# A change to a kernel

A Trainium2 kernel in Tile. Each change is traced through the code before it is run; then its result is given, and at the end why.

## The inputs

From the reference program:

~~~python
D_MODEL = 1024
BATCH = 1
SEQ = 512
DEPTH = 1
CTX_LEN = 256
GRID_W = 64
W_R = 1280
H_R = 5
BW = W_R // H_R
LRU_C = 8.0
CONV_R = 4
CONV_R_LEFT = 2
W_G = 1024
H_G = 8
GC = W_G // H_G
CHUNK = 128
D_FF = 2816
N_MOD = 6
EPS = 1e-6
OFF_RX = 0
OFF_RG = OFF_RX + W_R
OFF_U = OFF_RG + W_R
OFF_V = OFF_U + W_G
OFF_GR = OFF_V + W_G
OFF_GG = OFF_GR + D_MODEL
N_IN = OFF_GG + D_MODEL
kernel_name = "hybrid_rglru_gmlp_convffn_diffusion_block"
_first_inputs = setup_inputs
_narrow_inputs = setup_inputs
~~~

The reference program's inputs, by name, type and shape:

~~~text
x: float32 [1, 512, 1024]
c: float32 [1, 1024]
ctx: float32 [1, 256, 1024]
c_ctx: float32 [1024]
w_mod: float32 [1, 1024, 6144]
b_mod: float32 [1, 6144]
g_norm1: float32 [1, 1024]
w_in: float32 [1, 1024, 6656]
conv_w: float32 [1, 4, 1280]
conv_b: float32 [1, 1280]
lru_lam: float32 [1, 2, 1280]
lru_wa: float32 [1, 2, 5, 256, 256]
lru_ba: float32 [1, 2, 1280]
lru_wx: float32 [1, 2, 5, 256, 256]
lru_bx: float32 [1, 2, 1280]
g_v: float32 [1, 1024]
w_s: float32 [1, 8, 128, 128]
b_s: float32 [1, 128, 8]
w_pr: float32 [1, 1280, 1024]
w_pg: float32 [1, 1024, 1024]
w_out: float32 [1, 1024, 1024]
g_norm2: float32 [1, 1024]
w_up: float32 [1, 1024, 5632]
ffn_conv_w: float32 [1, 3, 3, 2816]
ffn_conv_b: float32 [1, 2816]
w_down: float32 [1, 2816, 1024]
g_final: float32 [1024]
~~~

## The kernel

This version passes the check below. Parts that the changes do not touch are left out, as marked.

~~~python
from contextlib import ExitStack
from itertools import count
import numpy as np
import concourse.bass as bass
import concourse.tile as tile
from concourse import mybir
from concourse.masks import make_identity
from concourse._compat import with_exitstack
F32 = mybir.dt.float32
F32R = mybir.dt.float32r
AF = mybir.ActivationFunctionType
ALU = mybir.AluOpType
PSUM = bass.MemoryType.PSUM
P = 128
D = 1024
T = 512
TC = 256
TT = T + TC
KD = D // P
W_R = 1280
NR = W_R // P
NH = 5
NG = 8
D_FF = 2816
NF = D_FF // P
GRID_W = 64
ROWS = T // GRID_W
EPS = 1e-6
BLK = 1024
NFIRST = 2
GR_AT = {4: (2, 3), 5: (4, 5, 6, 7)}
LEAD = 1
WARM = 24
CTX_AT = 3
STAGES = ((0, 12), (12, 22))
_cols = {}
_n = 0
for _name, _w in (
    ("bmod", 48), ("g1", 8), ("g2", 8), ("convw", 40), ("convb", 10),
    ("lam", 20), ("ba", 20), ("bx", 20), ("gv", 8), ("ffw", NF * 9), ("ffb", NF),
):
    _cols[_name] = _n
    _n += _w
NS = _n
class Weights:
    def __init__(self, tc, raw, hl, ahead):
        self.tc, nc = tc, tc.nc
        self.nc, self.raw, self.hl, self.ahead = nc, raw, hl, ahead
        self.boost = 0
        self.behind = self.last = None
        self.chain = None
        self.units = []
        self.blocks = []
        self.loaded = 0
        self.split = 0
        self.taken = 0
        self.tiles = {}
    def queued(self, dma):
        if self.chain is not None:
            if self.last is not None:
                self.chain(dma, self.last)
            self.last = dma
    def add(self, src, sizes, on_pool=False, extra=False):
        u = len(self.units)
        self.units.append((src, sum(sizes)))
        at = 0
        for n in sizes:
            self.blocks.append((u, at, n, on_pool, extra))
            at += n
    def load(self, u):
        while self.loaded <= u:
            src, n = self.units[self.loaded]
            t = self.raw.tile([P, 2 * BLK], F32, tag="raw", name=f"raw{self.loaded}")
            self.queued(self.nc.sync.dma_start(t[:, :n], src))
            self.tiles[self.loaded] = t
            self.loaded += 1
        return self.tiles[u]
    def prepare(self, upto):
        nc = self.nc
        while self.split <= min(upto, len(self.blocks) - 1):
            u, at, n, on_pool, extra = self.blocks[self.split]
            r = self.load(u)[:, at : at + n]
            hl = self.extra if extra else self.hl
            h = hl.tile([P, n], F32R, tag="wh", name=f"wh{self.split}")
            l = hl.tile([P, n], F32R, tag="wl", name=f"wl{self.split}")
            cast = nc.scalar.copy(h[:, :n], r)
            if self.behind is not None:
                self.behind(cast)
            eng = nc.gpsimd if on_pool else nc.vector
            eng.tensor_tensor(l[:, :n], r, h[:, :n].bitcast(F32), op=ALU.subtract)
            self.tiles["b", self.split] = (h, l)
            self.split += 1
    def take(self, ahead=None):
        i = self.taken
        self.taken += 1
        with self.tc.high_priority(offset=self.boost):
            self.prepare(i + (self.ahead if ahead is None else ahead))
        return self.tiles.pop(("b", i))
@with_exitstack
def hybrid_block(ctx: ExitStack, tc: tile.TileContext, a: dict, out: bass.AP):
    nc = tc.nc
    def pool(name, bufs=1, side="left"):
        return tc.tile_pool(name=name, bufs=bufs, side=side, reuse_waits="tile")
    def opened(name, bufs=1, side="left"):
        stack = ExitStack()
        return stack, stack.enter_context(pool(name, bufs, side))
# ... lines 107 to 109 left out
    ps = ctx.enter_context(tc.tile_pool(name="ps", bufs=6, space=PSUM))
    psx = ctx.enter_context(tc.tile_pool(name="psx", bufs=1, space=PSUM))
    auxs = count()
    def after(ins, other):
        tc.add_manual_dep(ins.ins, other.ins.name,
                          mybir.DependencyInfo(mybir.DependencyClass.NoSync, mybir.DependencyReason.DATA), reason="order")
        return ins
    def mm_tile(name):
        return ps.tile([P, T], F32, tag="mm", name=name)
    def aux_tile(name, slot=None):
        slot = next(auxs) % 2 if slot is None else slot
        return psx.tile([P, T], F32, tag=f"aux{slot}", name=name)
    def mm3(o, wh, wl, xh, xl, first, last):
        nc.tensor.matmul(o, wh, xh, start=first, stop=False)
        nc.tensor.matmul(o, wh, xl, start=False, stop=False)
        nc.tensor.matmul(o, wl, xh, start=False, stop=last)
    W = Weights(tc, wraw, whl, ahead=2)
    FW = (4 + NFIRST) * P
    for k in range(2):
        W.add(a["w_first"][0][:, k * FW : (k + 1) * FW], [FW], extra=True)
    for i in range(1, 4):
        W.add(a["w_first"][i], [FW] * 2, extra=True)
    def add_tiles(name, j, n=BLK, **kw):
        W.add(a[name][j], [n, n], **kw)
    for h in range(1, NH + 1):
# ... lines 135 to 143 left out
    for i in range(4):
        add_tiles("w_v", i)
    for i in range(5):
        add_tiles("w_pr", i)
    for jp in range(4):
        add_tiles("w_u", jp)
    for jp in range(4):
        add_tiles("w_gg", jp)
        add_tiles("w_pg", jp)
    for i in range(4):
        add_tiles("w_out", i)
    for i0, i1 in STAGES:
        for i in range(i0, i1):
            add_tiles("w_up", i, on_pool=i <= 1, extra=i == 0)
        for hf in range(2):
            for i in range(i0 // 2, i1 // 2):
                W.add(a["w_down"][hf, i], [BLK])
    sm = glob.tile([P, NS], F32, name="sm")
    def col(name, i, n=1):
        o = _cols[name] + i
        return sm[:, o : o + n]
    ident = glob.tile([P, P], F32, name="ident")
    make_identity(nc, ident)
    ones = glob.tile([P, P], F32, name="ones")
    nc.gpsimd.memset(ones, 1.0)
    cbx = glob.tile([P, D], F32, name="cbx")
    sc = glob.tile([P, KD], F32, name="sc")
    eps = glob.tile([P, 1], F32, name="eps")
    nc.gpsimd.memset(eps, EPS)
    inverse, roots = {}, {}
    def rstd_of(p, ss, tag, n=1, bias=None):
        r = p.tile([P, n], F32, tag=f"{tag}r", name=f"{tag}r", bufs=2)
        roots[tag] = nc.scalar.activation(r, ss, AF.Sqrt, scale=1.0 / D, bias=eps if bias is None else bias)
        inverse[tag] = nc.vector.reciprocal(r, r)
        return r
    def spread_rows(o, r, n):
        for t in range(n):
            mm = nc.tensor.matmul(o[:, t * P : (t + 1) * P], r[:, t : t + 1].to_broadcast([P, P]), ident,
                                  start=True, stop=True)
        return mm
    hxp, hx_pool = opened("hx")
    hxh = hx_pool.tile([P, KD, T], F32R, name="hxh")
    hxl = hx_pool.tile([P, KD, T], F32R, name="hxl")
    rxp, rx_pool = opened("rx", side="right")
    hch = rx_pool.tile([P, KD, TC], F32R, name="hch")
    hcl = rx_pool.tile([P, KD, TC], F32R, name="hcl")
    exp, W.extra = opened("whl1", bufs=KD, side="right")
    rx_ps, rg_ps = {}, {}
    with pool("pro", side="right") as pro:
        crow = pro.tile([2 * KD, P], F32, name="crow")
        W.chain = after
        W.queued(nc.sync.dma_start(crow, a["c_row"]))
        wms = {}
        def load_mod(k):
            wms[k] = pro.tile([P, 2, KD, P], F32, tag="wm", name=f"wm{k}", bufs=3)
            W.queued(nc.sync.dma_start(wms[k].rearrange("p s k c -> p (s k c)"), a["w_mod01"][k]))
        xin = pro.tile([P, KD, T], F32, name="xin")
        cin = pro.tile([P, KD, TC], F32, name="cin")
# ... lines 202 to 209 left out
        sig = pro.tile([2 * KD, P], F32, name="sig")
        nc.scalar.activation(sig, crow, AF.Sigmoid)
        rooted = nc.scalar.activation(pro.tile([2 * KD, 1], F32, name="root"), sig[:, 0:1], AF.Sqrt)
        nc.vector.tensor_tensor(sig, sig, crow, op=ALU.mult)
        c32 = pro.tile([P, KD, 32], F32, name="c32")
        nc.gpsimd.memset(c32, 0.0)
        warm = mm_tile("warm")
        ahead = None
        psc = mm_tile("psc")
        for n in range(WARM):
            if n == WARM // 4:
                ahead = after(nc.tensor.transpose(psc[:, : 2 * KD], sig, ident[: 2 * KD, : 2 * KD]), ahead)
            mm = nc.tensor.matmul(warm[:, :P], ident, ones, start=True, stop=True)
            ahead = after(mm, ahead) if ahead else mm
        nc.vector.tensor_copy(c32[:, :, 0:2], psc[:, : 2 * KD].rearrange("p (n k) -> p k n", n=2))
        copied = nc.vector.tensor_copy(sc, psc[:, :KD])
        sel = pro.tile([P, 2, 2], F32, name="sel")
        quarters = ident.rearrange("p (s h c) -> p s h c", s=2, h=2)
        nc.gpsimd.tensor_tensor(sel, quarters[:, :, 0, 0:2], quarters[:, :, 1, 0:2], op=ALU.add)
        bm1 = pro.tile([P, KD, 2], F32, name="bm1")
        mss = {}
        def mod_cols(k, behind):
            pm = aux_tile(f"pm{k}", 1)
            for kk in range(KD // 2):
                for s in range(2):
                    for h in range(2):
                        at = 64 * s + 32 * h
                        mm = nc.tensor.matmul(pm[at : at + 32, :P], c32[:, 4 * h + kk, :], wms[k][:, s, 4 * h + kk, :],
                                              start=kk == 0, stop=kk == KD // 2 - 1, tile_position=(0, at))
                        if kk == 0 and s == 0 and h == 0:
                            after(mm, behind)
            rows = pro.tile([P, P], F32, tag="mrow", name=f"mrow{k}", bufs=2)
            nc.scalar.copy(rows, pm[:, :P])
            nc.tensor.matmul(pm[:, P : P + 4], rows, sel.rearrange("p s n -> p (s n)"), start=True, stop=True)
            ms = mss[k] = pro.tile([P, 2, 2], F32, tag="ms", name=f"ms{k}", bufs=KD)
            nc.vector.tensor_tensor(ms, pm[:, P : P + 4].rearrange("p (s n) -> p n s", s=2),
                                    bm1[:, k].unsqueeze(1).to_broadcast([P, 2, 2]), op=ALU.add)
            nc.vector.tensor_scalar(ms[:, :, 1], ms[:, :, 1], col("g1", k), None, op0=ALU.mult)
        rb = pro.tile([P, TT], F32, name="rb")
        ones1 = ones[:, 0:1]
        def norm_sums(name, x, r0, n, gate=lambda ins, k: ins):
            sqs = pro.tile([P, r0], F32, name=f"sqs{name}")
            gate(nc.scalar.activation(sqs, x[:, 0, :], AF.Square), 0)
            for k in range(1, KD):
                q = pro.tile([P, T], F32, tag="sq", name=f"sq{name}{k}", bufs=3)[:, :r0]
                gate(nc.scalar.activation(q, x[:, k, :], AF.Square), k)
                add = nc.vector.tensor_tensor(sqs, sqs, q, op=ALU.add)
                if name == "x" and k == 1:
                    after(add, copied)
            pss = aux_tile(f"pss{name}", 0)
            for t in range(n):
                mm = nc.tensor.matmul(pss[:, t : t + 1], sqs[:, t * P : (t + 1) * P], ones1, start=True, stop=True)
            r = rstd_of(pro, pss[:, :n], f"n1{name}", n)
            prb = aux_tile(f"rb{name}", 0)[:, :r0]
            return prb, spread_rows(prb, r, n), mm
        prb, _, summed = norm_sums("x", xin, T, T // P, lambda ins, j: after(ins, rooted))
        hxs = [roots["n1x"]]
        W.behind = lambda cast: after(cast, hxs[-1])
        turned = inverse["n1x"]
        after(nc.vector.tensor_copy(bm1[:, :, 0], col("bmod", 0, KD)), turned)
        after(nc.vector.tensor_scalar(bm1[:, :, 1], col("bmod", KD, KD), 1.0, None, op0=ALU.add), turned)
        mod_cols(0, summed)
        gr_ps = {j: mm_tile(f"gr{j}") for j in range(NFIRST)}
        for j in range(2):
            rx_ps[j] = mm_tile(f"rx{j}")
            rg_ps[j] = mm_tile(f"rg{j}")
        starts = {}
        def products(k, wh, wl, outs):
            xs = ((hxh[:, k, :], hxl[:, k, :]), (hch[:, k, :], hcl[:, k, :]))
            for o, j, n in outs:
                c = slice(j * P, (j + 1) * P)
                for m, (w, x) in enumerate(((wh, xs[n][0]), (wh, xs[n][1]), (wl, xs[n][0]))):
                    first, last = k == 0 and m == 0, k == KD - 1 and m == 2
                    mm = nc.tensor.matmul(o, w[:, c], x, start=first and (n == 0 or j == 0), stop=last and (n == 0 or j == 1))
                    if (first or last) and n:
                        if j:
                            after(mm, shared)
                        shared = mm
                        if first and not j:
                            starts["c"] = mm
            return mm
        OUTS = [(rx_ps[j], j, 0) for j in range(2)] + [(rg_ps[j], 2 + j, 0) for j in range(2)]
        OUTS += [(gr_ps[j], 4 + j, 0) for j in range(NFIRST)]
        PARTS = ((xin, TC, TT, hxh, hxl), (cin, 0, TC, hch, hcl))
        def mod_h(k, n, spread=None):
            src, lo, hi, dh, dl = PARTS[n]
            x, sh = src[:, k, :], mss[k][:, n, 0:1]
            nc.vector.scalar_tensor_tensor(x, x, mss[k][:, n, 1:2], rb[:, lo:hi] if spread is None else spread,
                                           op0=ALU.mult, op1=ALU.mult)
            act = nc.scalar.activation(dh[:, k, :], x, AF.Identity, bias=sh)
            if n == 0:
                hxs.append(act)
            nc.vector.scalar_tensor_tensor(dl[:, k, :], x, sh, dh[:, k, :].bitcast(F32), op0=ALU.add, op1=ALU.subtract)
# ... lines 303 to 305 left out
        blks, ready = [], 0
        for k in range(KD):
# ... lines 308 to 317 left out
            if k == 0:
                W.queued(nc.sync.dma_start(cin.rearrange("p k t -> p (k t)"), a["ctx"]))
            mm = products(k, *blks[k], OUTS[:1])
            if k + 1 < KD:
                mod_cols(k + 1, mm)
                mod_h(k + 1, 0)
            last = products(k, *blks[k], OUTS[1:])
            if k == CTX_AT + 1:
                cprb, _, _ = norm_sums("c", cin, TC, TC // P, lambda ins, j: after(ins, hxs[CTX_AT + 1 + j // 4]))
                normed = nc.scalar.copy(rb[:, :TC], cprb)
            if k > CTX_AT + 1:
                for _ in range(3):
                    if ready < KD:
                        mod_h(ready, 1)
                        ready += 1
        rxc = aux_tile("rxc", 0)
        COUTS = [(rxc[:, j * TC : (j + 1) * TC], j, 1) for j in range(2)]
        for k in range(KD):
            products(k, *blks[k], COUTS)
        after(starts["c"], last)
        for j in range(2):
            rx_ps[j] = (rx_ps[j], COUTS[j][0])
        W.prepare(KD + 1)
        W.chain = W.behind = None
    exp.close()
    W.boost = 1000
    amp, am_pool = opened("am")
    am = am_pool.tile([P, KD, T], F32, name="am")
    for j, pg in gr_ps.items():
        gated = nc.scalar.activation(am[:, j, :], pg, AF.Sigmoid)
    with pool("cb") as cp:
        cs = cp.tile([P, D], F32, name="cs")
# ... lines 350 to 352 left out
    yr = yr_pool.tile([P, NR, T], F32, name="yr")
    def gemm(o, blk, xh, xl, nk=KD):
        wh, wl = blk
        for k in range(nk):
            c = slice(k * P, (k + 1) * P)
            mm3(o, wh[:, c], wl[:, c], xh[:, k, :], xl[:, k, :], k == 0, k == nk - 1)
    lam = col("lam", 0, 20)
    nsp8 = glob.tile([P, 20], F32, name="nsp8")
    sp4 = glob.tile([P, 20], F32, name="sp4")
    with pool("lamp") as lp:
        z = lp.tile([P, 20], F32, name="z")
        s = lp.tile([P, 20], F32, name="s")
        s2 = lp.tile([P, 20], F32, name="s2")
        q = lp.tile([P, 20], F32, name="q")
        after(nc.vector.scalar_tensor_tensor(z, lam, -1.0, lam, op0=ALU.mult, op1=ALU.max), inverse["n1c"])
        after(nc.scalar.activation(z, z, AF.Exp, scale=-1.0), gated)
# ... lines 369 to 380 left out
    lru = rxp.enter_context(pool("lru", side="right"))
    PADW = 2 + TC + 2 + T + 1
    CW = PADW - 3
    XO = TC + 2
    pads = []
    for i in range(2):
        t = lru.tile([P, PADW], F32, name=f"pad{i}")
# ... lines 388 to 392 left out
    def rx_head(h):
        if h > 0:
            for jj in range(2):
                j = 2 * h + jj
                blk = W.take()
                rx_ps[j] = (mm_tile(f"rx{j}"), mm_tile(f"rxc{j}")[:, :TC])
                gemm(rx_ps[j][0], blk, hxh, hxl)
                gemm(rx_ps[j][1], blk, hch, hcl)
        xr[h] = lru.tile([P, 2, TT], F32, tag="xr", name=f"xr{h}", bufs=2)
        xrh[h] = lru.tile([P, 2, TT], F32R, tag="xrh", name=f"xrh{h}")
        xrl[h] = lru.tile([P, 2, TT], F32R, tag="xrl", name=f"xrl{h}")
        for jj in range(2):
            j = 2 * h + jj
            px, pc = rx_ps.pop(j)
            pad = pads[jj]
            nc.scalar.copy(pad[:, 2 : 2 + TC], pc)
            nc.scalar.copy(pad[:, 4 + TC : 4 + TC + T], px)
            acc = lru.tile([P, CW], F32, tag="cacc", name=f"cacc{j}", bufs=1)
            nc.vector.tensor_scalar(acc, pad[:, 0:CW], col("convw", 4 * j), col("convb", j),
                                    op0=ALU.mult, op1=ALU.add)
            for k in (1, 2):
                nc.vector.scalar_tensor_tensor(acc, pad[:, k : k + CW], col("convw", 4 * j + k), acc,
                                               op0=ALU.mult, op1=ALU.add)
            for lo, n, at in ((0, TC, 0), (XO, T, TC)):
                nc.vector.scalar_tensor_tensor(xr[h][:, jj, at : at + n], pad[:, lo + 3 : lo + 3 + n],
                                               col("convw", 4 * j + 3), acc[:, lo : lo + n],
                                               op0=ALU.mult, op1=ALU.add)
            nc.scalar.copy(xrh[h][:, jj, :], xr[h][:, jj, :])
            nc.vector.tensor_tensor(xrl[h][:, jj, :], xr[h][:, jj, :], xrh[h][:, jj, :].bitcast(F32),
                                    op=ALU.subtract)
    def rg_head(h):
        for jj in range(2):
            j = 2 * h + jj
            if h > 0:
                rg_ps[j] = mm_tile(f"rg{j}")
                gemm(rg_ps[j], W.take(), hxh, hxl)
            rgs[j] = lru.tile([P, T], F32, tag="rg", name=f"rgs{j}", bufs=3)
            nc.scalar.activation(rgs[j], rg_ps.pop(j), AF.Gelu_apprx_tanh)
    def gates_head(h):
        r, i, av = {}, {}, {}
        for d in range(2):
            wh, wl = W.take()
            for jj in range(2):
# ... lines 436 to 438 left out
                r[u] = lru.tile([P, TT], F32, tag="r", name=f"r{h}{u}", bufs=4)
                i[u] = lru.tile([P, TT], F32, tag="i", name=f"i{h}{u}", bufs=4)
# ... lines 441 to 451 left out
        for u in range(4):
            ci = 10 * (u // 2) + 2 * h + u % 2
            av[u] = lru.tile([P, TT], F32, tag="a", name=f"a{h}{u}", bufs=4)
# ... lines 455 to 475 left out
    def merge_gate(j):
        pg = mm_tile(f"gr{j}")
        gemm(pg, W.take(), hxh, hxl)
        nc.scalar.activation(am[:, j, :], pg, AF.Sigmoid)
# ... lines 480 to 489 left out
    rxp.close()
    late = ctx.enter_context(pool("late", side="right"))
    m5 = late.tile([P, D], F32, name="m5")
    nc.gpsimd.dma_start(m5, a["rows"][0])
    mcol = late.tile([P, 3, KD], F32, name="mcol")
    vp, v_pool = opened("v", side="right")
    vg = v_pool.tile([P, 4, D], F32, name="vg")
    yhp, yh_pool = opened("yrhl", side="right")
    yrh = yh_pool.tile([P, NR, T], F32R, name="yrh")
    yrl = yh_pool.tile([P, NR, T], F32R, name="yrl")
    for hf in range(2):
        pv = [mm_tile(f"v{hf}{t}") for t in range(4)]
        for kb in range(4):
            wh, wl = W.take()
            for t in range(4):
                for q in range(2):
# ... lines 506 to 510 left out
    for j in range(0, NR, 2):
        nc.scalar.copy(yrh[:, j : j + 2, :], yr[:, j : j + 2, :])
        nc.vector.tensor_tensor(yrl[:, j : j + 2, :], yr[:, j : j + 2, :], yrh[:, j : j + 2, :].bitcast(F32),
                                op=ALU.subtract)
    yrp.close()
    mop, mo_pool = opened("mod")
    for t in range(4):
        junk = mo_pool.tile([P, D], F32, tag="junk", name=f"vj{t}")
        ss = mo_pool.tile([P, 1], F32, tag="vss", name=f"vss{t}", bufs=2)
        nc.scalar.activation(junk, vg[:, t, :], AF.Square, accum_out=ss)
        r = rstd_of(mo_pool, ss, "nv")
        nc.vector.tensor_scalar(vg[:, t, :], vg[:, t, :], r, None, op0=ALU.mult)
    macc = []
    def mod_step(n, k, p):
        wm = p.tile([P, D], F32, tag="wmod", name=f"wmod{n}{k}", bufs=2)
        nc.gpsimd.dma_start(wm, a["w_mod25"][n - 2, k])
        if n < 5:
            m = mcol[:, n - 2, k : k + 1]
            nc.vector.scalar_tensor_tensor(wm, wm, 1.0, cbx, op0=ALU.mult, op1=ALU.mult, accum_out=m)
            if k == KD - 1:
                m = mcol[:, n - 2, :]
                nc.vector.tensor_tensor(m, m, col("bmod", 8 * n, KD), op=ALU.add)
                if n == 4:
                    nc.vector.scalar_tensor_tensor(m, m, 1.0, col("g2", 0, KD), op0=ALU.add, op1=ALU.mult)
        elif k == 0:
            macc.append(late.tile([P, D], F32, name="macc"))
            nc.vector.tensor_scalar(macc[0], wm, sc[:, k : k + 1], None, op0=ALU.mult)
        else:
            nc.vector.scalar_tensor_tensor(macc[0], wm, sc[:, k : k + 1], macc[0], op0=ALU.mult, op1=ALU.add)
    def mod_rows5():
        for hf in range(2):
            c = slice(hf * T, (hf + 1) * T)
            pb = aux_tile(f"mb{hf}")
            nc.tensor.matmul(pb, ones, macc[0][:, c], start=True, stop=True)
            nc.vector.tensor_tensor(m5[:, c], m5[:, c], pb, op=ALU.add)
# ... lines 546 to 560 left out
    mgh = mg_pool.tile([P, KD, T], F32R, name="mgh")
    mgl = mg_pool.tile([P, KD, T], F32R, name="mgl")
    ygp, yg_pool = opened("yg", side="right")
    ygh = yg_pool.tile([P, KD, T], F32R, name="ygh")
    ygl = yg_pool.tile([P, KD, T], F32R, name="ygl")
    with pool("sp") as sp:
        wst = sp.tile([P, NG, P], F32, name="wst")
        nc.gpsimd.dma_start(wst, a["w_st"])
        bsb = sp.tile([P, NG, P], F32, name="bsb")
        nc.gpsimd.dma_start(bsb, a["b_sb"])
        for j in range(NG):
            pu = mm_tile(f"u{j}")
            gemm(pu, W.take(), hxh, hxl)
            ug = sp.tile([P, T], F32, tag="ug", name=f"ug{j}", bufs=2)
            nc.scalar.activation(ug, pu, AF.Gelu_apprx_tanh)
            pz = mm_tile(f"s{j}")
            for n in range(4):
                nc.tensor.matmul(pz[:, n * P : (n + 1) * P], vg[:, n, j * P : (j + 1) * P], wst[:, j, :],
                                 start=True, stop=True)
            s = sp.tile([P, 4, P], F32, tag="s", name=f"s{j}s", bufs=2)
            for n in range(4):
                nc.vector.scalar_tensor_tensor(s[:, n, :], pz[:, n * P : (n + 1) * P], col("gv", j), bsb[:, j, :],
                                               op0=ALU.mult, op1=ALU.add)
            nc.vector.tensor_tensor(ug, ug, s.rearrange("p n c -> p (n c)"), op=ALU.mult)
            nc.scalar.copy(ygh[:, j, :], ug)
            nc.vector.tensor_tensor(ygl[:, j, :], ug, ygh[:, j, :].bitcast(F32), op=ALU.subtract)
            mod_step(4, j, sp)
    with pool("gg") as gg:
        for jp in range(4):
            gr = {}
            for jj in range(2):
                j = 2 * jp + jj
                pg = mm_tile(f"gg{j}")
                gemm(pg, W.take(), hxh, hxl)
                gr[jj] = gg.tile([P, T], F32, tag="gate", name=f"gg{j}s", bufs=4)
                nc.scalar.activation(gr[jj], pg, AF.Sigmoid)
            for jj in range(2):
                j = 2 * jp + jj
                pp = mm_tile(f"pg{j}")
                gemm(pp, W.take(), ygh, ygl)
                nc.vector.tensor_tensor(gr[jj], pp, gr[jj], op=ALU.mult)
                nc.vector.tensor_tensor(gr[jj], gr[jj], am[:, j, :], op=ALU.add)
                nc.scalar.copy(mgh[:, j, :], gr[jj])
                nc.vector.tensor_tensor(mgl[:, j, :], gr[jj], mgh[:, j, :].bitcast(F32), op=ALU.subtract)
                mod_step(5, j, gg)
    ygp.close()
    amp.close()
    hxp.close()
    x1p = ctx.enter_context(pool("x1"))
    x1c = x1p.tile([P, KD, T], F32, name="x1c")
    for i in range(4):
        nc.gpsimd.dma_start(x1c[:, 2 * i : 2 * i + 2, :].rearrange("p k t -> p (k t)"), a["xc"][i])
    x1 = x1p.tile([P, 4, D], F32, name="x1")
    gfb = x1p.tile([P, D], F32, name="gfb")
    nc.gpsimd.dma_start(gfb, a["rows"][1])
    h2_pool = ctx.enter_context(pool("h2"))
    h2h = h2_pool.tile([P, KD, T], F32R, name="h2h")
    h2l = h2_pool.tile([P, KD, T], F32R, name="h2l")
    def gemm_part(o, blk, xh, xl, lo, hi, ks):
        wh, wl = blk
        for k in ks:
            c = slice(k * P, (k + 1) * P)
            mm3(o[:, lo:hi], wh[:, c], wl[:, c], xh[:, k, lo:hi], xl[:, k, lo:hi], k == 0, k == KD - 1)
    HALVES = ((0, T // 2), (T // 2, T))
    pu, blk = {}, {}
    exp, W.extra = opened("whl2", bufs=2, side="right")
    with pool("norm") as norm:
        nc.scalar.activation(norm.tile([P, 1], F32, name="warm"), ones[:, 0:1], AF.Sqrt)
        sqs = norm.tile([P, T], F32, name="sqs")
        def out_post(j, po, lo, hi):
            x = x1c[:, j, lo:hi]
            nc.vector.scalar_tensor_tensor(x, po[:, lo:hi], mcol[:, 0, j : j + 1], x, op0=ALU.mult, op1=ALU.add)
            if j == 0:
                nc.scalar.activation(sqs[:, lo:hi], x, AF.Square)
                return
            sq = norm.tile([P, T], F32, tag="sq", name=f"osq{j}{lo}", bufs=2)
            nc.scalar.activation(sq[:, lo:hi], x, AF.Square)
            nc.vector.tensor_tensor(sqs[:, lo:hi], sqs[:, lo:hi], sq[:, lo:hi], op=ALU.add)
        def norm2(lo, hi):
            n = (hi - lo) // P
            pss = aux_tile(f"qss{lo}")
            for t in range(n):
                nc.tensor.matmul(pss[:, t : t + 1], sqs[:, lo + t * P : lo + (t + 1) * P], ones[:, 0:1],
                                 start=True, stop=True)
            r = rstd_of(norm, pss[:, :n], "n2", n)
            prb = aux_tile(f"qrb{lo}")[:, : hi - lo]
            spread_rows(prb, r, n)
            rb = norm.tile([P, hi - lo], F32, tag="rb", name=f"rb2{lo}", bufs=2)
            nc.scalar.copy(rb, prb)
            for k in range(KD):
                h = norm.tile([P, hi - lo], F32, tag="h", name=f"h2{lo}{k}", bufs=4)
                sh = mcol[:, 1, k : k + 1]
                nc.vector.scalar_tensor_tensor(h, x1c[:, k, lo:hi], mcol[:, 2, k : k + 1], rb,
                                               op0=ALU.mult, op1=ALU.mult)
                nc.scalar.activation(h2h[:, k, lo:hi], h, AF.Identity, bias=sh)
                nc.vector.scalar_tensor_tensor(h2l[:, k, lo:hi], h, sh, h2h[:, k, lo:hi].bitcast(F32),
                                               op0=ALU.add, op1=ALU.subtract)
        SPLIT = 5
        for j in range(SPLIT):
            po = mm_tile(f"o{j}")
            gemm(po, W.take(), mgh, mgl)
            out_post(j, po, 0, T)
            if j == 1:
                mod_rows5()
        pos, blks = {}, {}
        for j in range(SPLIT, KD):
            pos[j] = mm_tile(f"o{j}")
            blks[j] = W.take()
        FIRST = ((0, 0), (0, 1), (1, 0), (1, 1))
        def out_half(lo, hi):
            for j in range(SPLIT, KD):
                gemm_part(pos[j], blks[j], mgh, mgl, lo, hi, range(KD))
                out_post(j, pos[j], lo, hi)
        def up_half(lo, hi, ks):
            for k in ks:
                for u in FIRST:
                    gemm_part(pu[u], blk[u], h2h, h2l, lo, hi, [k])
        out_half(*HALVES[0])
        norm2(*HALVES[0])
        out_half(*HALVES[1])
        for u in FIRST:
            pu[u] = mm_tile(f"up{u[0]}{u[1]}")
        for n, u in enumerate(FIRST):
            blk[u] = W.take(ahead=3 - n)
        up_half(*HALVES[0], range(KD // 2))
        norm2(*HALVES[1])
        up_half(*HALVES[0], range(KD // 2, KD))
        up_half(*HALVES[1], range(KD))
    exp.close()
    mgp.close()
    vp.close()
    def residual(t, hf, po, p, tag, lo=0, hi=T):
        c = slice(hf * T + lo, hf * T + hi)
        tmp = p.tile([P, T], F32, tag="res", name=f"res{tag}{t}{hf}{lo}", bufs=2)[:, lo:hi]
        nc.vector.tensor_tensor(tmp, po[:, : hi - lo], m5[:, c], op=ALU.mult)
        nc.vector.tensor_tensor(x1[:, t, c], x1[:, t, c], tmp, op=ALU.add)
    left = {}
    def sum_sq(t, c0, c1):
        junk = fw.tile([P, T], F32, tag="junk", name=f"fj{t}{c0}", bufs=2)
        ss = fw.tile([P, 1], F32, tag="ss", name=f"fss{t}{c0}", bufs=12)
        nc.scalar.activation(junk[:, : c1 - c0], x1[:, t, c0:c1], AF.Square, accum_out=ss)
        return ss
    def final_left(t):
        left[t] = sum_sq(t, 0, T)
        nc.vector.tensor_scalar(left[t], left[t], 1.0 / D, EPS, op0=ALU.mult, op1=ALU.add)
        nc.gpsimd.tensor_tensor(x1c[:, t, :], x1[:, t, :T], gfb[:, :T], op=ALU.mult)
    def final_right(t, cuts):
        sums = [sum_sq(t, T + lo, T + hi) for lo, hi in cuts]
        for x in sums[:-1]:
            nc.vector.scalar_tensor_tensor(left[t], x, 1.0 / D, left[t], op0=ALU.mult, op1=ALU.add)
        r = rstd_of(fw, sums[-1], "n3", bias=left[t])
        rows = out[t * P : (t + 1) * P]
        a0, a1 = x1c[:, t, :], x1[:, t, T:]
        nc.scalar.activation(a0, a0, AF.Copy, scale=r)
        nc.sync.dma_start(rows[:, :T], a0)
        nc.vector.scalar_tensor_tensor(a1, a1, r, gfb[:, T:], op0=ALU.mult, op1=ALU.mult)
        nc.sync.dma_start(rows[:, T:], a1)
    def token_major(t):
        for hf in range(2):
            tp = aux_tile(f"tq{t}{hf}")
            for q in range(4):
                nc.tensor.transpose(tp[:, q * P : (q + 1) * P], x1c[:, 4 * hf + q, t * P : (t + 1) * P], ident)
            nc.scalar.copy(x1[:, t, hf * T : (hf + 1) * T], tp)
    fp, f_pool = opened("f", side="right")
    fw = ctx.enter_context(pool("ffn"))
    fs = {}
    def up_post(i, pg, pv):
        g3 = pg.rearrange("p (r c) -> p r c", c=GRID_W)
        acc = fw.tile([P, ROWS, GRID_W], F32, tag="acc", name=f"acc{i}", bufs=2)
        nc.scalar.activation(acc, g3, AF.Identity, scale=col("ffw", 9 * i + 4), bias=col("ffb", i))
        for q in (0, 1, 2, 3, 5, 6, 7, 8):
            dy, dx = q // 3 - 1, q % 3 - 1
            r0, r1 = max(0, -dy), ROWS - max(0, dy)
            c0, c1 = max(0, -dx), GRID_W - max(0, dx)
            o = acc[:, r0:r1, c0:c1]
            nc.vector.scalar_tensor_tensor(o, g3[:, r0 + dy : r1 + dy, c0 + dx : c1 + dx], col("ffw", 9 * i + q), o,
                                           op0=ALU.mult, op1=ALU.add)
        accf = acc.rearrange("p r c -> p (r c)")
        nc.scalar.activation(accf, accf, AF.Gelu_apprx_tanh)
        f = fw.tile([P, T], F32, tag="f", name=f"f{i}", bufs=2)
        nc.vector.tensor_tensor(f, accf, pv, op=ALU.mult)
        fh = f_pool.tile([P, T], F32R, tag="fh", name=f"fh{i}", bufs=14)
        fl = f_pool.tile([P, T], F32R, tag="fl", name=f"fl{i}", bufs=14)
        nc.scalar.copy(fh, f)
        nc.vector.tensor_tensor(fl, f, fh.bitcast(F32), op=ALU.subtract)
        fs[i] = (fh, fl)
    def down_mm(o, t, blk, k0, nk, first, last, lo=0, hi=T):
        wh, wl = blk
        for q in range(nk):
            fh, fl = fs[k0 + q]
            xs, ws = slice(t * P, (t + 1) * P), slice(q * T + lo, q * T + hi)
            mm3(o[:, : hi - lo], fh[:, xs], fl[:, xs], wh[:, ws], wl[:, ws], first and q == 0, last and q == nk - 1)
# ... lines 753 to 788 left out
_SHAPES_OUT = (1, T, D)
# ... lines 790 to 805 left out
    wm = np.asarray(v["w_mod"][0])
# ... lines 807 to 809 left out
    def stat(w, nk):
        w = np.asarray(w)
        return w.reshape(nk, P, -1, P).transpose(2, 1, 0, 3)
    def pairs(w, nk=KD):
        s = stat(w, nk)
        return f(s.reshape(s.shape[0] // 2, 2, P, nk * P).transpose(0, 2, 1, 3).reshape(-1, P, 2 * nk * P))
    def mov(w):
        w = np.asarray(w).reshape(-1, 4, P, 2, T)
        return f(w.transpose(3, 0, 2, 1, 4).reshape(-1, P, 4 * T))
    wi = np.asarray(v["w_in"][0])
    orx, org, ou, ov, ogr, ogg = 0, W_R, 2 * W_R, 2 * W_R + D, 2 * W_R + 2 * D, 2 * W_R + 3 * D
    first = np.concatenate([wi[:, orx : orx + 256], wi[:, org : org + 256], wi[:, ogr : ogr + NFIRST * P]], axis=1)
# ... lines 822 to 829 left out
    lru = np.stack([np.asarray(v["lru_wa"][0]), np.asarray(v["lru_wx"][0])])
# ... lines 831 to 842 left out
def kernel(**inputs):
# ... lines 844 to 847 left out
    for name, arr in _layout(inputs).items():
        arrays[f"in_{name}"] = arr
        aps[name] = nc.dram_tensor(f"in_{name}", arr.shape, F32, kind="ExternalInput").ap()
    out = nc.dram_tensor("out_0", (T, D), F32, kind="ExternalOutput").ap()
# ... lines 852 to 856 left out
~~~

## The check

Each version is built for the chip and then run in the instruction-level simulator with its race detector on. The run must end, and the outputs must be finite and agree with the reference within bounds. A version can fail by a data race, a semaphore race, a deadlock, NaN or inf, wrong values, a read of memory that it has not written, or a refusal by the build. The simulator fills memory that was never written with NaN and refuses most reads of bytes that still belong to an earlier tile. Tile gives a tile its slot at its first write; tiles of one tag take their slots in the order in which the code first writes them, while other ready work may be reordered; a deadlock over slots is found when the kernel is built. The race detector takes semaphore waits and drains, with what follows from them, as order. Queue order serves between TensorE's matmuls and transposes, except in the row-tile case below; on another engine it does not order a compute instruction's write after an earlier compute instruction's read, whatever the distance. It also counts as data races, when nothing orders them, two engines on one PSUM bank and 32-partition quadrant, reads included; two matmuls from different row tiles of one tiling mode into one bank and quadrant; and two Pool instructions in which different Q7 cores both read or both write the same 16 partitions, the cores being counted from each operand's start partition. A wait on an engine's compute instruction covers its earlier compute instructions. Most reads of SBUF or PSUM bytes last written under another tensor's name are refused, padding included.

## Change 1, to the kernel above

~~~diff
--- before.py
+++ after.py
@@ -30,7 +30,7 @@
 NFIRST = 2
 GR_AT = {4: (2, 3), 5: (4, 5, 6, 7)}
 LEAD = 1
-WARM = 24
+WARM = 15
 CTX_AT = 3
 STAGES = ((0, 12), (12, 22))
 _cols = {}
@@ -81,8 +81,9 @@
             u, at, n, on_pool, extra = self.blocks[self.split]
             r = self.load(u)[:, at : at + n]
             hl = self.extra if extra else self.hl
-            h = hl.tile([P, n], F32R, tag="wh", name=f"wh{self.split}")
-            l = hl.tile([P, n], F32R, tag="wl", name=f"wl{self.split}")
+            w = n if extra else BLK
+            h = hl.tile([P, w], F32R, tag="wh", name=f"wh{self.split}")
+            l = hl.tile([P, w], F32R, tag="wl", name=f"wl{self.split}")
             cast = nc.scalar.copy(h[:, :n], r)
             if self.behind is not None:
                 self.behind(cast)
@@ -154,7 +155,7 @@
         add_tiles("w_out", i)
     for i0, i1 in STAGES:
         for i in range(i0, i1):
-            add_tiles("w_up", i, on_pool=i <= 1, extra=i == 0)
+            add_tiles("w_up", i, extra=i <= 1)
         for hf in range(2):
             for i in range(i0 // 2, i1 // 2):
                 W.add(a["w_down"][hf, i], [BLK])
@@ -214,61 +215,97 @@
         c32 = pro.tile([P, KD, 32], F32, name="c32")
         nc.gpsimd.memset(c32, 0.0)
         warm = mm_tile("warm")
-        ahead = None
+        line = []
+        def in_line(mm):
+            if line:
+                after(mm, line[-1])
+            line.append(mm)
+            return mm
+        def idle(n):
+            for _ in range(n):
+                in_line(nc.tensor.matmul(warm[:, :P], ident, ones, start=True, stop=True))
         psc = mm_tile("psc")
-        for n in range(WARM):
-            if n == WARM // 4:
-                ahead = after(nc.tensor.transpose(psc[:, : 2 * KD], sig, ident[: 2 * KD, : 2 * KD]), ahead)
-            mm = nc.tensor.matmul(warm[:, :P], ident, ones, start=True, stop=True)
-            ahead = after(mm, ahead) if ahead else mm
+        idle(WARM // 3)
+        in_line(nc.tensor.transpose(psc[:, : 2 * KD], sig, ident[: 2 * KD, : 2 * KD]))
+        idle(WARM - WARM // 3)
         nc.vector.tensor_copy(c32[:, :, 0:2], psc[:, : 2 * KD].rearrange("p (n k) -> p k n", n=2))
         copied = nc.vector.tensor_copy(sc, psc[:, :KD])
         sel = pro.tile([P, 2, 2], F32, name="sel")
         quarters = ident.rearrange("p (s h c) -> p s h c", s=2, h=2)
         nc.gpsimd.tensor_tensor(sel, quarters[:, :, 0, 0:2], quarters[:, :, 1, 0:2], op=ALU.add)
-        bm1 = pro.tile([P, KD, 2], F32, name="bm1")
+        bm1 = pro.tile([P, KD], F32, name="bm1")
         mss = {}
-        def mod_cols(k, behind):
+        def mod_strips(k, order):
             pm = aux_tile(f"pm{k}", 1)
             for kk in range(KD // 2):
                 for s in range(2):
                     for h in range(2):
                         at = 64 * s + 32 * h
-                        mm = nc.tensor.matmul(pm[at : at + 32, :P], c32[:, 4 * h + kk, :], wms[k][:, s, 4 * h + kk, :],
-                                              start=kk == 0, stop=kk == KD // 2 - 1, tile_position=(0, at))
-                        if kk == 0 and s == 0 and h == 0:
-                            after(mm, behind)
+                        order(nc.tensor.matmul(pm[at : at + 32, :P], c32[:, 4 * h + kk, :], wms[k][:, s, 4 * h + kk, :],
+                                               start=kk == 0, stop=kk == KD // 2 - 1, tile_position=(0, at)))
             rows = pro.tile([P, P], F32, tag="mrow", name=f"mrow{k}", bufs=2)
-            nc.scalar.copy(rows, pm[:, :P])
-            nc.tensor.matmul(pm[:, P : P + 4], rows, sel.rearrange("p s n -> p (s n)"), start=True, stop=True)
+            return pm, rows, nc.scalar.copy(rows, pm[:, :P])
+        def mod_turn(k, pm, rows):
+            mm = nc.tensor.matmul(pm[:, P : P + 4], rows, sel.rearrange("p s n -> p (s n)"), start=True, stop=True)
             ms = mss[k] = pro.tile([P, 2, 2], F32, tag="ms", name=f"ms{k}", bufs=KD)
-            nc.vector.tensor_tensor(ms, pm[:, P : P + 4].rearrange("p (s n) -> p n s", s=2),
-                                    bm1[:, k].unsqueeze(1).to_broadcast([P, 2, 2]), op=ALU.add)
-            nc.vector.tensor_scalar(ms[:, :, 1], ms[:, :, 1], col("g1", k), None, op0=ALU.mult)
+            nc.vector.tensor_scalar(ms[:, :, 1], pm[:, P + 2 : P + 4], bm1[:, k : k + 1], col("g1", k),
+                                    op0=ALU.add, op1=ALU.mult)
+            nc.vector.tensor_scalar(ms[:, :, 0], pm[:, P : P + 2], col("bmod", k), None, op0=ALU.add)
+            return mm
+        def mod_cols(k, behind):
+            first = []
+            def order(mm):
+                if not first:
+                    after(mm, behind)
+                first.append(mm)
+            mod_turn(k, *mod_strips(k, order)[:2])
         rb = pro.tile([P, TT], F32, name="rb")
         ones1 = ones[:, 0:1]
-        def norm_sums(name, x, r0, n, gate=lambda ins, k: ins):
-            sqs = pro.tile([P, r0], F32, name=f"sqs{name}")
-            gate(nc.scalar.activation(sqs, x[:, 0, :], AF.Square), 0)
+        def norm_sums(name, x, r0, n):
+            sqs = pro.tile([P, T], F32, tag="sqs", name=f"sqs{name}")[:, :r0]
+            gate = lambda k: hxs[CTX_AT + 1 + k // 4]
+            after(nc.scalar.activation(sqs, x[:, 0, :], AF.Square), gate(0))
             for k in range(1, KD):
-                q = pro.tile([P, T], F32, tag="sq", name=f"sq{name}{k}", bufs=3)[:, :r0]
-                gate(nc.scalar.activation(q, x[:, k, :], AF.Square), k)
-                add = nc.vector.tensor_tensor(sqs, sqs, q, op=ALU.add)
-                if name == "x" and k == 1:
-                    after(add, copied)
+                q = pro.tile([P, T], F32, tag="sq", name=f"sq{name}{k}", bufs=4)[:, :r0]
+                after(nc.scalar.activation(q, x[:, k, :], AF.Square), gate(k))
+                nc.vector.tensor_tensor(sqs, sqs, q, op=ALU.add)
             pss = aux_tile(f"pss{name}", 0)
             for t in range(n):
-                mm = nc.tensor.matmul(pss[:, t : t + 1], sqs[:, t * P : (t + 1) * P], ones1, start=True, stop=True)
+                nc.tensor.matmul(pss[:, t : t + 1], sqs[:, t * P : (t + 1) * P], ones1, start=True, stop=True)
             r = rstd_of(pro, pss[:, :n], f"n1{name}", n)
             prb = aux_tile(f"rb{name}", 0)[:, :r0]
-            return prb, spread_rows(prb, r, n), mm
-        prb, _, summed = norm_sums("x", xin, T, T // P, lambda ins, j: after(ins, rooted))
-        hxs = [roots["n1x"]]
+            spread_rows(prb, r, n)
+            return prb
+        sqs = {0: pro.tile([P, T], F32, tag="sqs", name="sqx0")}
+        for k in range(1, KD):
+            sqs[k] = pro.tile([P, T], F32, tag="sq", name=f"sqx{k}", bufs=4)
+        for k in range(KD - 1):
+            after(nc.scalar.activation(sqs[k], xin[:, k, :], AF.Square), rooted)
+        for k in range(1, 4):
+            add = nc.vector.tensor_tensor(sqs[0], sqs[0], sqs[k], op=ALU.add)
+            if k == 1:
+                after(add, copied)
+        add = after(nc.vector.tensor_tensor(sqs[7], xin[:, 7, :], xin[:, 7, :], op=ALU.mult), add)
+        add = nc.vector.tensor_tensor(sqs[6], sqs[6], sqs[7], op=ALU.add)
+        pss = aux_tile("pssx", 0)
+        for k in (0, 4, 5, 6):
+            for t in range(4):
+                in_line(nc.tensor.matmul(pss[:, t : t + 1], sqs[k][:, t * P : (t + 1) * P], ones1,
+                                         start=k == 0 and t == 0, stop=k == 6 and t == 3))
+            if k != 6:
+                idle(1)
+        r = rstd_of(pro, pss[:, :4], "n1x", 4)
+        after(nc.vector.tensor_scalar(bm1, col("bmod", KD, KD), 1.0, None, op0=ALU.add), add)
+        pm, rows, turn = mod_strips(0, in_line)
+        prb = aux_tile("rbx", 0)
+        for t in range(4):
+            in_line(nc.tensor.matmul(prb[:, t * P : (t + 1) * P], r[:, t : t + 1].to_broadcast([P, P]), ident,
+                                     start=True, stop=True))
+            if t == 1:
+                in_line(mod_turn(0, pm, rows))
+        idle(6)
+        hxs = [turn]
         W.behind = lambda cast: after(cast, hxs[-1])
-        turned = inverse["n1x"]
-        after(nc.vector.tensor_copy(bm1[:, :, 0], col("bmod", 0, KD)), turned)
-        after(nc.vector.tensor_scalar(bm1[:, :, 1], col("bmod", KD, KD), 1.0, None, op0=ALU.add), turned)
-        mod_cols(0, summed)
         gr_ps = {j: mm_tile(f"gr{j}") for j in range(NFIRST)}
         for j in range(2):
             rx_ps[j] = mm_tile(f"rx{j}")
@@ -281,6 +318,8 @@
                 for m, (w, x) in enumerate(((wh, xs[n][0]), (wh, xs[n][1]), (wl, xs[n][0]))):
                     first, last = k == 0 and m == 0, k == KD - 1 and m == 2
                     mm = nc.tensor.matmul(o, w[:, c], x, start=first and (n == 0 or j == 0), stop=last and (n == 0 or j == 1))
+                    if first and not n:
+                        after(mm, line[-1])
                     if (first or last) and n:
                         if j:
                             after(mm, shared)
@@ -323,7 +362,7 @@
                 mod_h(k + 1, 0)
             last = products(k, *blks[k], OUTS[1:])
             if k == CTX_AT + 1:
-                cprb, _, _ = norm_sums("c", cin, TC, TC // P, lambda ins, j: after(ins, hxs[CTX_AT + 1 + j // 4]))
+                cprb = norm_sums("c", cin, TC, TC // P)
                 normed = nc.scalar.copy(rb[:, :TC], cprb)
             if k > CTX_AT + 1:
                 for _ in range(3):
@@ -407,7 +446,7 @@
             pad = pads[jj]
             nc.scalar.copy(pad[:, 2 : 2 + TC], pc)
             nc.scalar.copy(pad[:, 4 + TC : 4 + TC + T], px)
-            acc = lru.tile([P, CW], F32, tag="cacc", name=f"cacc{j}", bufs=1)
+            acc = lru.tile([P, 896], F32, tag="cacc", name=f"cacc{j}", bufs=1)[:, :CW]
             nc.vector.tensor_scalar(acc, pad[:, 0:CW], col("convw", 4 * j), col("convb", j),
                                     op0=ALU.mult, op1=ALU.add)
             for k in (1, 2):
@@ -491,7 +530,7 @@
     late = ctx.enter_context(pool("late", side="right"))
     m5 = late.tile([P, D], F32, name="m5")
     nc.gpsimd.dma_start(m5, a["rows"][0])
-    mcol = late.tile([P, 3, KD], F32, name="mcol")
+    mcol = late.tile([P, P // KD, KD], F32, name="mcol")
     vp, v_pool = opened("v", side="right")
     vg = v_pool.tile([P, 4, D], F32, name="vg")
     yhp, yh_pool = opened("yrhl", side="right")
@@ -521,8 +560,8 @@
         r = rstd_of(mo_pool, ss, "nv")
         nc.vector.tensor_scalar(vg[:, t, :], vg[:, t, :], r, None, op0=ALU.mult)
     macc = []
-    def mod_step(n, k, p):
-        wm = p.tile([P, D], F32, tag="wmod", name=f"wmod{n}{k}", bufs=2)
+    def mod_step(n, k, p, bufs=2):
+        wm = p.tile([P, D], F32, tag="wmod", name=f"wmod{n}{k}", bufs=bufs)
         nc.gpsimd.dma_start(wm, a["w_mod25"][n - 2, k])
         if n < 5:
             m = mcol[:, n - 2, k : k + 1]
@@ -578,13 +617,11 @@
                 nc.tensor.matmul(pz[:, n * P : (n + 1) * P], vg[:, n, j * P : (j + 1) * P], wst[:, j, :],
                                  start=True, stop=True)
             s = sp.tile([P, 4, P], F32, tag="s", name=f"s{j}s", bufs=2)
-            for n in range(4):
-                nc.vector.scalar_tensor_tensor(s[:, n, :], pz[:, n * P : (n + 1) * P], col("gv", j), bsb[:, j, :],
-                                               op0=ALU.mult, op1=ALU.add)
+            nc.vector.scalar_tensor_tensor(s, pz.rearrange("p (n c) -> p n c", n=4), col("gv", j),
+                                           bsb[:, j].unsqueeze(1).to_broadcast([P, 4, P]), op0=ALU.mult, op1=ALU.add)
             nc.vector.tensor_tensor(ug, ug, s.rearrange("p n c -> p (n c)"), op=ALU.mult)
             nc.scalar.copy(ygh[:, j, :], ug)
             nc.vector.tensor_tensor(ygl[:, j, :], ug, ygh[:, j, :].bitcast(F32), op=ALU.subtract)
-            mod_step(4, j, sp)
     with pool("gg") as gg:
         for jp in range(4):
             gr = {}
@@ -602,7 +639,8 @@
                 nc.vector.tensor_tensor(gr[jj], gr[jj], am[:, j, :], op=ALU.add)
                 nc.scalar.copy(mgh[:, j, :], gr[jj])
                 nc.vector.tensor_tensor(mgl[:, j, :], gr[jj], mgh[:, j, :].bitcast(F32), op=ALU.subtract)
-                mod_step(5, j, gg)
+                mod_step(4, j, gg, 3)
+                mod_step(5, j, gg, 3)
     ygp.close()
     amp.close()
     hxp.close()
@@ -610,7 +648,6 @@
     x1c = x1p.tile([P, KD, T], F32, name="x1c")
     for i in range(4):
         nc.gpsimd.dma_start(x1c[:, 2 * i : 2 * i + 2, :].rearrange("p k t -> p (k t)"), a["xc"][i])
-    x1 = x1p.tile([P, 4, D], F32, name="x1")
     gfb = x1p.tile([P, D], F32, name="gfb")
     nc.gpsimd.dma_start(gfb, a["rows"][1])
     h2_pool = ctx.enter_context(pool("h2"))
@@ -623,7 +660,7 @@
             mm3(o[:, lo:hi], wh[:, c], wl[:, c], xh[:, k, lo:hi], xl[:, k, lo:hi], k == 0, k == KD - 1)
     HALVES = ((0, T // 2), (T // 2, T))
     pu, blk = {}, {}
-    exp, W.extra = opened("whl2", bufs=2, side="right")
+    exp, W.extra = opened("whl2", bufs=4, side="right")
     with pool("norm") as norm:
         nc.scalar.activation(norm.tile([P, 1], F32, name="warm"), ones[:, 0:1], AF.Sqrt)
         sqs = norm.tile([P, T], F32, name="sqs")
@@ -636,7 +673,7 @@
             sq = norm.tile([P, T], F32, tag="sq", name=f"osq{j}{lo}", bufs=2)
             nc.scalar.activation(sq[:, lo:hi], x, AF.Square)
             nc.vector.tensor_tensor(sqs[:, lo:hi], sqs[:, lo:hi], sq[:, lo:hi], op=ALU.add)
-        def norm2(lo, hi):
+        def sums2(lo, hi):
             n = (hi - lo) // P
             pss = aux_tile(f"qss{lo}")
             for t in range(n):
@@ -647,12 +684,16 @@
             spread_rows(prb, r, n)
             rb = norm.tile([P, hi - lo], F32, tag="rb", name=f"rb2{lo}", bufs=2)
             nc.scalar.copy(rb, prb)
+            return rb
+        def norm2(rb, lo, hi):
             for k in range(KD):
                 h = norm.tile([P, hi - lo], F32, tag="h", name=f"h2{lo}{k}", bufs=4)
                 sh = mcol[:, 1, k : k + 1]
                 nc.vector.scalar_tensor_tensor(h, x1c[:, k, lo:hi], mcol[:, 2, k : k + 1], rb,
                                                op0=ALU.mult, op1=ALU.mult)
-                nc.scalar.activation(h2h[:, k, lo:hi], h, AF.Identity, bias=sh)
+                turned = nc.scalar.activation(h2h[:, k, lo:hi], h, AF.Identity, bias=sh)
+                if lo and k == KD // 2:
+                    W.behind = lambda cast: after(cast, turned)
                 nc.vector.scalar_tensor_tensor(h2l[:, k, lo:hi], h, sh, h2h[:, k, lo:hi].bitcast(F32),
                                                op0=ALU.add, op1=ALU.subtract)
         SPLIT = 5
@@ -665,7 +706,7 @@
         pos, blks = {}, {}
         for j in range(SPLIT, KD):
             pos[j] = mm_tile(f"o{j}")
-            blks[j] = W.take()
+            blks[j] = W.take(ahead=2 + j - SPLIT)
         FIRST = ((0, 0), (0, 1), (1, 0), (1, 1))
         def out_half(lo, hi):
             for j in range(SPLIT, KD):
@@ -676,15 +717,17 @@
                 for u in FIRST:
                     gemm_part(pu[u], blk[u], h2h, h2l, lo, hi, [k])
         out_half(*HALVES[0])
-        norm2(*HALVES[0])
+        rb = sums2(*HALVES[0])
         out_half(*HALVES[1])
+        norm2(rb, *HALVES[0])
         for u in FIRST:
             pu[u] = mm_tile(f"up{u[0]}{u[1]}")
         for n, u in enumerate(FIRST):
             blk[u] = W.take(ahead=3 - n)
-        up_half(*HALVES[0], range(KD // 2))
-        norm2(*HALVES[1])
-        up_half(*HALVES[0], range(KD // 2, KD))
+        up_half(*HALVES[0], range(3))
+        rb = sums2(*HALVES[1])
+        up_half(*HALVES[0], range(3, KD))
+        norm2(rb, *HALVES[1])
         up_half(*HALVES[1], range(KD))
     exp.close()
     mgp.close()
@@ -723,6 +766,7 @@
             nc.scalar.copy(x1[:, t, hf * T : (hf + 1) * T], tp)
     fp, f_pool = opened("f", side="right")
     fw = ctx.enter_context(pool("ffn"))
+    x1 = fw.tile([P, 4, D], F32, name="x1")
     fs = {}
     def up_post(i, pg, pv):
         g3 = pg.rearrange("p (r c) -> p r c", c=GRID_W)
~~~

### Trace

1. Hunks, in order.
 - WARM goes from 24 to 15.
 - `prepare`: tiles get width `w = n if extra else BLK`; the cast and subtract still use `[:, :n]`.
 - w_up: `on_pool` goes; `extra=i <= 1` marks four blocks.
 - Prologue: a chained PE `line`; `bm1` becomes [P,8]; `mod_cols` splits into `mod_strips` and `mod_turn`; the x sums use dict `sqs`, tags "sqs" and "sq" (4 bufs), and accumulate in bank aux0.
 - `products` gains one edge; the `norm_sums("c")` call changes.
 - `cacc` is 896 wide; `mcol` is [P,16,8].
 - `mod_step` takes `bufs`; the n=4 steps move from `sp` to `gg`.
 - Four spatial scalar_tensor_tensor become one.
 - `x1` moves to `fw`; whl2 has 4 bufs; `norm2` splits into `sums2` and `norm2`; takes and `up_half` are regrouped.

2. Weight blocks. FW = 6·128 = 768, and the first units give 1+1+2+2+2 = 8 extra blocks against KD = 8 slots. Non-extra consumers such as `gemm` slice columns inside n. The slicing in `gates_head` is left out. Does any printed read reach unwritten padding? `wh[:, c]` with k<8 ends at 1024 = BLK, which is written where n = BLK, so no.

3. Extra w_up blocks. Let w_out be b..b+7 and up be b+8... The last w_pg take, with ahead 2, reaches b+1, so no extra block is prepared before whl2 opens. Takes j=5,6,7 use ahead 2,3,4 and reach b+7, b+9, b+11. The FIRST takes reach b+8+n+3-n = b+11. That is four extras in four slots, all inside the open pool, so no slot wait arises. The subtracts fall on `nc.vector`, a legal engine for SBUF data.

4. PE line. idle(5), the transpose, idle(10). All are same-engine order edges. `warm` and `psc` hold 2 of 6 "mm" slots; the six accumulators need two slots back. Could `warm` be released only after something that needs those accumulators? Its last access is idle(6), after prb; prb needs `r`, which needs pss, xin and the squares. None needs products. `after(mm, line[-1])` in products points the same way. No cycle.

5. x sums. ACT writes sqx0..sqx6; "sq" slots hold sqx1..4. sqx5 takes sqx1's slot after the k=1 add, sqx6 takes sqx2's after k=2, sqx7 takes sqx3's after k=3. The sqs[7] multiply follows the k=3 add through its edge. The k=1 add waits behind `copied`, which needs only the transpose and sig. sqs[0] holds 0..3, sqs[6] holds 6+7, and 4 and 5 stand alone: eight squares, each once.

6. pss accumulation. Does start only at k=0,t=0 leave columns 1..3 accumulating on stale data? The Trainium skill's PSUM page says a first matmul clears written bits over the whole 2 KiB bank for the quadrants written; all four are written here. So t=1..3 at k=0 overwrite, and k=4,5,6 add. Nothing else starts in aux0 meanwhile: idle writes `warm`, another bank. ACT's sqrt reads after the last matmul through Tile's tracking. Sound.

7. Modulation. `mod_strips(0)` fills aux1 in four 32-column tiles of one row tile, each quadrant with its own kk=0 start. ACT copies rows; `mod_turn` starts in the same bank only after that copy, since it reads `rows`. Values: slot 1 = (pm[P+2:P+4] + bmod+1)·g1, slot 0 = pm[P:P+2] + bmod. The old `(s n)` layout gives the same pairs. The two pointer scalars share fp32, and only one tensor input is PSUM. bm1 is written before mod_turn(0) is traced. The prb matmuls land in aux0 after pss is released, each with its own start. `turn` is an ACT copy, so edges from casts stay on ACT.

8. Context sums. At k=4 the gates are hxs[4] and hxs[5]. hxs[0] is `turn`; the printed loop appends mod_h 1..5 by then, so index 5 exists even before counting the left-out call for k=0. "sqs" has one slot: sqsc waits for the pss reads of sqx0, already issued. `inverse["n1c"]` is still set by `rstd_of`. Lines 303-305 and 308-317 are left out; no claim rests on them.

9. Space in the prologue. The "sq" family goes from 2+1+6 to 2+8 KiB, a growth of about 1 KiB. The raw and whl depths are in left-out lines, so no total can be formed. `cacc` grows by 504 B, mcol by 416 B. The growth is small but not proven to fit.

10. mod_step moves. `gg` holds gate 4·2 KiB and wmod 3·4 KiB = 20 KiB; `sp` held 24 KiB with its wmod, beside the same neighbours. mcol[:,2] is filled for k=0..7 in `gg`, finished at j=7, and first read in `norm2`. mcol[:,0] and [:,1] are not moved. Padding rows 3..15 are never read.

11. Spatial op. `pz` viewed [P,4,128], bsb broadcast with a zero step over n, `s` [P,4,128]: shapes agree, one PSUM input, all partitions from 0. All four pz blocks are written by their matmuls first.

12. Norm. sums2(0,256) reads sqs[:, :256] after the first out_half; the second half writes other columns. up_half covers ks 0..2, then 3..7, of half 0, then all of half 1; each half starts at k=0, and half 0 is complete before half 1 clears bits in the bank. `norm2(rb, 256, 512)` is traced before up_half(1), so h2h's right half has its writer. `pos` holds 3 and `pu` 4 of 6 slots, so one pu waits for a pos that out_half has finished with.

13. `W.behind` in norm2 closes over `turned`. Is late binding harmful? Later casts are placed behind the k=7 activation, which needs no later weight, as all w_out and extra casts are already traced. No cycle.

14. x1. Its 16 KiB leaves the x1 pool and whl2 gains 2·8 = 16 KiB, so the norm phase balances; in the ffn phase 16 KiB moves pools. Closures bind `x1` by name, and every printed writer, `token_major` first, only runs when called; its calls lie in the left-out tail. `rb` rebinding comes after every mod_h call.

15. Weighing. No certain fault appears. The riskiest new access is the shared-bank pss accumulation, closed by `start=k == 0 and t == 0` clearing the whole bank. The remaining doubt is a refusal for space in the prologue. A pass is forecast.

Verdict before the run: it passes the check (chance of passing: 85 in 100).

### Result

The version passed the check. It also gave the right result on a Trainium2 chip.

## Why change 1 passed

A near version read memory that it had not written, or went out of bounds:

~~~text
RuntimeError: Attempt to read data for sbuf tensor bm1_146 (id: 28) accessed memory that's uninitialized
~~~

From that version to this one:

~~~diff
--- before.py
+++ after.py
@@ -287,5 +287,5 @@
                 after(add, copied)
         add = after(nc.vector.tensor_tensor(sqs[7], xin[:, 7, :], xin[:, 7, :], op=ALU.mult), add)
-        nc.vector.tensor_tensor(sqs[6], sqs[6], sqs[7], op=ALU.add)
+        add = nc.vector.tensor_tensor(sqs[6], sqs[6], sqs[7], op=ALU.add)
         pss = aux_tile("pssx", 0)
         for k in (0, 4, 5, 6):
@@ -296,4 +296,5 @@
                 idle(1)
         r = rstd_of(pro, pss[:, :4], "n1x", 4)
+        after(nc.vector.tensor_scalar(bm1, col("bmod", KD, KD), 1.0, None, op0=ALU.add), add)
         pm, rows, turn = mod_strips(0, in_line)
         prb = aux_tile("rbx", 0)
@@ -306,5 +307,4 @@
         hxs = [turn]
         W.behind = lambda cast: after(cast, hxs[-1])
-        after(nc.vector.tensor_scalar(bm1, col("bmod", KD, KD), 1.0, None, op0=ALU.add), add)
         gr_ps = {j: mm_tile(f"gr{j}") for j in range(NFIRST)}
         for j in range(2):
~~~

The easiest place to break was the new `bm1`. `mod_turn(0, ...)` reads `bm1[:, k : k + 1]` as a pointer scalar, so `bm1` needs a writer earlier in the code. Tile orders a read after the writes already traced. An instruction traced later cannot supply the value.

In this version the line `after(nc.vector.tensor_scalar(bm1, col("bmod", KD, KD), 1.0, None, op0=ALU.add), add)` stands before `mod_strips(0, in_line)`, hence before `in_line(mod_turn(0, pm, rows))`. Its source `sm` is not this tile, and the `add` edge only places it behind the last square add on the same engine.

In the near version the same line stood after `W.behind = lambda cast: after(cast, hxs[-1])`, past the `mod_turn(0, ...)` call. The read was traced first. The message names `bm1_146` as uninitialized, and the moved line is its only writer in the printed code; the reader is likely the `mod_turn` for k = 0, since the message names no instruction. The rule comes from that message and from the order of the code.

The second possible break, four column groups in one bank, holds by `start=k == 0 and t == 0`: the Trainium skill's PSUM page has a first matmul clear the whole bank's bits over the written quadrants.

The trace in hindsight. Step 7 decided it: "bm1 is written before mod_turn(0) is traced" is the exact point where the near version failed. Step 15 ranked the `pss` accumulation as riskiest instead, though step 6 had closed it soundly.

Recounted: 8 extra blocks at 768 columns, `prepare` reaching b+11, 504 B for `cacc`, 416 B for `mcol`, 20 against 24 KiB in `gg` and `sp`, and 16 KiB on each side for `x1` and whl2.

The result settles the prologue space doubt of steps 9 and 15. Steps 2, 8, 9 and 14 met left-out lines and marked them.

To carry over. When a change moves the first reader of a tile earlier, as with `mod_turn` pulled between the row-spreading matmuls, check that all it reads of that tile has a writer traced above the call; an ordering edge on a writer traced below does not help the read.
